# A change to a kernel

A Trainium2 kernel in Tile. Each change is traced through the code before it is run; then its result is given, and at the end why.

## The inputs

From the reference program:

~~~python
D_MODEL = 1024
BATCH = 1
SEQ = 256
DEPTH = 2
DEC_BATCH = 8
DEC_SEQ = 1
PAST_LEN = 256
PAGE_SIZE = 128
HEAD_DIM = 64
D_SB = D_MODEL // 2
D_RWKV = D_MODEL // 2
N_HEADS_SB = D_SB // HEAD_DIM
N_HEADS_RWKV = D_RWKV // HEAD_DIM
RANK_DECAY = D_MODEL // 16
RANK_ICLR = D_MODEL // 16
RANK_GATE = D_MODEL // 8
SB_COLS = 3 * D_SB
RWKV_SPLITS = [D_RWKV, 2 * D_RWKV, 3 * D_RWKV, 3 * D_RWKV + RANK_DECAY, 3 * D_RWKV + RANK_DECAY + RANK_ICLR]
RWKV_COLS = 3 * D_RWKV + RANK_DECAY + RANK_ICLR + RANK_GATE
IN_COLS = SB_COLS + RWKV_COLS
Q_BLOCK = 128
SB_BIAS_LO = -7.0
SB_BIAS_HI = -4.0
S5_GROUP = 16
S5_GROUPS = D_MODEL // S5_GROUP
S5_STATE = 64
D_FF = ((8 * D_MODEL // 3 + 127) // 128) * 128
N_EVEN = (DEPTH + 1) // 2
N_ODD = DEPTH // 2
DN_ALPHA = (2.0 * DEPTH) ** 0.25
DN_BETA = (8.0 * DEPTH) ** -0.25
LN_EPS = 1e-5
GN_EPS = 64e-5
kernel_name = 'hybrid_sb_rwkv7_s5_macaron_deepnorm_step'
_first_inputs = setup_inputs
_narrow_inputs = setup_inputs
~~~

The reference program's inputs, by name, type and shape:

~~~text
x_prompt: float32 [1, 256, 1024]
x_sample: float32 [8, 1, 1024]
cache_k_sb: float32 [1, 20, 128, 8, 64]
cache_v_sb: float32 [1, 20, 128, 8, 64]
page_table: int32 [8, 2]
state_wkv: float32 [1, 8, 8, 64, 64]
state_shift: float32 [1, 8, 1792]
state_s5: float32 [1, 8, 64, 64, 2]
ln_g: float32 [2, 3, 1024]
ln_b: float32 [2, 3, 1024]
ffn1_wg: float32 [2, 1024, 2816]
ffn1_wu: float32 [2, 1024, 2816]
ffn1_wd: float32 [2, 2816, 1024]
ffn2_wg: float32 [2, 1024, 2816]
ffn2_wu: float32 [2, 1024, 2816]
ffn2_wd: float32 [2, 2816, 1024]
w_in_even: float32 [1, 1024, 3328]
w_out_even: float32 [1, 1024, 1024]
sb_bias: float32 [1, 8]
mu_shift: float32 [1, 1792]
w0: float32 [1, 512]
w_w2: float32 [1, 64, 512]
a0: float32 [1, 512]
w_a2: float32 [1, 64, 512]
w_g2: float32 [1, 128, 512]
k_k: float32 [1, 512]
k_a: float32 [1, 512]
r_k: float32 [1, 8, 64]
gn_g: float32 [1, 512]
gn_b: float32 [1, 512]
lam_re: float32 [1, 64, 64]
lam_im: float32 [1, 64, 64]
log_dt: float32 [1, 64]
b_re: float32 [1, 64, 64, 16]
b_im: float32 [1, 64, 64, 16]
c_re: float32 [1, 64, 16, 64]
c_im: float32 [1, 64, 16, 64]
d_skip: float32 [1, 1024]
w_glu_out: float32 [1, 1024, 1024]
w_glu_gate: float32 [1, 1024, 1024]
~~~

## The kernel

This version passes the check below. Parts that the changes do not touch are left out, as marked.

~~~python
import math
from contextlib import ExitStack, contextmanager
import numpy as np
import concourse.bass as bass
import concourse.tile as tile
from concourse import mybir
F32 = mybir.dt.float32
F32R = mybir.dt.float32r
BF16 = mybir.dt.bfloat16
I32 = mybir.dt.int32
AF = mybir.ActivationFunctionType
ALU = mybir.AluOpType
AX = mybir.AxisListType
PSUM = bass.MemoryType.PSUM
DRAM = bass.MemoryType.DRAM
NP = 256
NB = 8
NT = NP + NB
NO = NT + 2
D = 1024
KD = 8
# ... lines 22 to 54 left out
def constants():
    c = np.zeros((128, NCST), np.float32)
    p = np.arange(128)[:, None]
    f = np.arange(128)[None, :]
# ... lines 59 to 61 left out
    c[:, C_GRAM:C_GRAM + 128] = np.where(f < 64, t > p % 64, t >= p % 64)
# ... lines 63 to 68 left out
    for i in range(6):
        w = 2 ** i
        t = np.arange(64)[None, :]
# ... lines 72 to 74 left out
    c[:, C_SCAN:C_SCAN + NP:64] = 0.0
    c[:, C_SCAN + NP:C_SCAN + NT] = 0.0
    c[:, C_HEAD:C_HEAD + 8] = (p % 32 == np.arange(8)[None, :])
    f = np.arange(64)[None, :]
    c[:, C_DM:C_DM + 64] = (p % 64 == f)
    f = np.arange(128)[None, :]
    c[:, C_CEN:C_CEN + 128] = (p == f) - (p // 64 == f // 64) / 64.0
    return c
def select():
    p, i, g = np.arange(128)[:, None, None], np.arange(4)[None, :, None], np.arange(32)[None, None, :]
    return (p == 4 * g + i).astype(np.float32)
def gu(layer, f, first):
    o = []
    if first:
        for k in range(KD):
            for m in range(G1):
                o += [(f + "_wg", layer, k, m), (f + "_wu", layer, k, m)]
    for m in range(G1 if first else 0, KF):
# ... lines 93 to 96 left out
def even_order():
    o = [("w_in_even", 0, k, m) for k in range(KD) for m in FIRST_IN]
    o += [("w_in_even", 0, k, m) for m in NEXT_IN + LAST_IN for k in range(KD)]
    o += [("w_out_even", 0, k, m) for m in range(KD) for k in range(4)]
# ... lines 101 to 106 stand in the diff
    o = []
    for k in range(KD - 1):
        o += glu(k, range(GG))
    for k in range(KD - 1):
        o += glu(k, [GG])
    for k in range(KD - 1, KD):
        o += glu(k, range(GG + 1))
    for m in range(GG + 1, KD):
# ... lines 115 to 121 left out
    at, sizes = [0], [2, 4] + [2 * G1] * (KD - 1)
    while at[-1] < n:
        at.append(min(n, at[-1] + (sizes.pop(0) if sizes else BPC)))
    return at
# ... lines 126 to 133 stand in the diff
        self.cur = 0
        self.next_load = 0
        self.next_split = 0
# ... lines 137 to 147 stand in the diff
        raw = self.raws.pop(0)
        w = (self.at[c + 1] - self.at[c]) * 128
        wh = self.w_p.tile([128, BPC * 128], F32R, tag="wh", name="wh")
        wl = self.w_p.tile([128, BPC * 128], F32R, tag="wl", name="wl")
        nc.scalar.copy(wh[:, :w], raw[:, :w])
        nc.vector.tensor_tensor(out=wl[:, :w], in0=raw[:, :w], in1=wh[:, :w], op=ALU.subtract)
        self.tiles[c] = (wh, wl)
    def take(self, key):
        assert self.order[self.pos] == key, (self.order[self.pos], key)
        if self.pos == self.at[self.cur + 1]:
            self.cur += 1
        c, b = self.cur, self.pos - self.at[self.cur]
        while self.next_load < min(c + 1 + self.ahead, self.n):
            self.load(self.next_load)
            self.next_load += 1
        while self.next_split < min(c + 1 + SPLIT * (not self.hold), self.n):
            self.split(self.next_split)
            self.next_split += 1
        self.pos += 1
        if b == 0:
            self.tiles.pop(c - 1, None)
        wh, wl = self.tiles[c]
        return wh[:, b * 128:(b + 1) * 128], wl[:, b * 128:(b + 1) * 128]
class Trunk:
    def __init__(self, ctx, tc, a, order):
        self.tc, self.nc, self.a = tc, tc.nc, a
        nc = self.nc
        def pool(n, b, **k):
            return ctx.enter_context(tc.tile_pool(name=n, bufs=b, **k))
        self.const = pool("const", 1)
        self.xp = pool("xp", 1)
# ... lines 179 to 185 stand in the diff
        self.turn = [self.const.tile([128, 32], F32, name=n) for n in ("turn_c", "turn_s", "turn_m")]
        self.last = []
        self.eps = self.const.tile([128, 4], F32, name="eps")
        nc.vector.memset(self.eps[:, 0:1], LN_EPS)
        nc.vector.memset(self.eps[:, 1:2], GN_EPS)
        nc.vector.memset(self.eps[:, 3:4], -0.5 * GN_EPS)
        nc.scalar.activation(self.eps[:, 2:3], self.eps[:, 0:1], AF.Silu)
        self.ones = self.cst[:, C_ONES:C_ONES + 128]
        self.ident = self.cst[:, C_ID:C_ID + 128]
    def load(self):
        nc, a = self.nc, self.a
        self.new_x()
        for k0, k1 in ((0, 1), (1, 2), (2, 4), (4, 8)):
            nc.scalar.dma_start(out=self.xn[:, k0:k1, :], in_=a["x"][:, k0:k1, :])
# ... lines 200 to 215 left out
    def ps(self, shape, name, tag="mm"):
        g = self.groups[tag].pop(0)
        self.groups[tag].append(g)
        t = self.psum.tile([128, 512], F32, tag=g, name=name, bufs=BANKS[g])
        n = int(np.prod(shape[1:]))
        t = t[:shape[0], :n]
        if len(shape) == 3:
            t = t.rearrange("p (a b) -> p a b", b=shape[2])
        elif len(shape) == 4:
            t = t.rearrange("p (a b c) -> p a b c", b=shape[2], c=shape[3])
        return t
    def block(self, ps, key, xh, xl, start, stop):
        wh, wl = self.ws.take(key)
        mm = self.nc.tensor.matmul
        mm(ps, lhsT=wh, rhs=xh, start=start, stop=False)
        mm(ps, lhsT=wh, rhs=xl, start=False, stop=False)
        self.last_mm = mm(ps, lhsT=wl, rhs=xh, start=False, stop=stop)
    @contextmanager
    def behind(self):
        with ExitStack() as c:
            for i in self.last:
                c.enter_context(self.tc.issue_after(i.ins))
            yield
    def advance(self):
        with self.tc.issue_after(self.last_v.ins):
            next(self.side, None)
    def new_r(self, ln, raw=True, tmp=None, pool=False):
        nc = self.nc
        self.r = self.xp.tile([128, KD, NT], F32, tag="r", name="r")
        self.raw = raw
        self.dk = tmp or (lambda: self.sp.tile([128, NT], F32, tag="h", name="dk"))
        self.add = (nc.gpsimd if pool else nc.vector).tensor_tensor
        if raw:
            self.rh = self.xp.tile([128, KD, NO], F32R, tag="rh", name="rh")
            self.rl = self.xp.tile([128, KD, NO], F32R, tag="rl", name="rl")
            s = slice(ln * 16, ln * 16 + 16)
# ... lines 252 to 255 left out
    def put_r(self, ln, m, ps, base=None):
        nc = self.nc
        mm = nc.tensor.matmul
        tt = nc.vector.tensor_tensor
        r = self.r[:, m, :]
        H = 2
# ... lines 262 to 266 left out
        if self.raw:
# ... lines 268 to 270 left out
        elif 1 < m < H:
            tt(out=self.acc, in0=self.acc, in1=r, op=ALU.add)
        if m == H - 1:
            mu = self.ps([128, NT], "mu", "ms")
            mm(mu, lhsT=self.ones, rhs=self.acc, start=True, stop=True)
            self.nmu = self.xp.tile([128, NT], F32, tag="mu", name="nmu")
            nc.scalar.activation(self.nmu, mu, AF.Copy, scale=-float(KD // H))
            nc.vector.scalar_tensor_tensor(out=self.acc, in0=self.nmu, scalar=float(H), in1=self.acc, op0=ALU.mult, op1=ALU.add)
        for k in () if m < H - 1 else range(H) if m < H else [m]:
            d = self.dk()
            tt(out=d, in0=self.r[:, k, :], in1=self.nmu, op=ALU.add)
# ... lines 282 to 288 left out
            else:
                if k >= H:
# ... lines 291 to 293 left out
        if self.raw:
# ... lines 295 to 297 left out
    def table(self, func, after):
        with self.tc.issue_after(after.ins):
            self.nc.scalar.activation(self.eps[:, 2:3], self.eps[:, 0:1], func)
    def stats(self):
        nc = self.nc
        tt = nc.vector.tensor_tensor
        d2 = self.sp.tile([128, NT], F32, tag="fixt", name="d2", bufs=3)
        nc.scalar.activation(d2, self.dl, AF.Square)
        self.rstd = self.xp.tile([128, NT], F32, tag="rstd", name="rstd")
# ... lines 307 to 320 stand in the diff
        if split:
            self.split_block(k)
    def unit(self, k):
        t = self.r[:, k, :]
        self.nc.vector.tensor_tensor(out=t, in0=t, in1=self.rstd, op=ALU.mult)
        return t
    def split_block(self, k):
        nc = self.nc
        nc.scalar.copy(self.xh[:, k, :], self.xn[:, k, :])
# ... lines 330 to 337 left out
    def fix(self, ps):
# ... lines 339 to 342 left out
        nc.vector.scalar_tensor_tensor(out=t, in0=self.nmu, scalar=c[:, 0:1], in1=ps[:, :NT], op0=ALU.mult, op1=ALU.add)
        nc.vector.tensor_tensor(out=t, in0=t, in1=self.rstd, op=ALU.mult)
        return t, c[:, 1:2]
    def ffn(self, layer, f, ln_in, ln_out, raw=True):
        nc = self.nc
        with ExitStack() as ctx:
            first = ln_in is None
            self.banks(mm="AABBBC", ms="D", aux="D")
            hp = ctx.enter_context(self.tc.tile_pool(name="hp", bufs=1))
# ... lines 352 to 354 left out
            ps = [self.ps([128, NO if raw_in else NT], f"raw{i}") for i in range(2 * G1)]
# ... lines 356 to 362 left out
            def gate(m, pg, pu):
# ... lines 364 to 366 left out
                nc.vector.scalar_tensor_tensor(out=h, in0=sg, scalar=0.5, in1=pu, op0=ALU.mult, op1=ALU.mult)
                self.last = [nc.scalar.copy(hh[:, m, :], h), self.last_mm]
                self.last_v = nc.vector.tensor_tensor(out=hl[:, m, :], in0=h, in1=hh[:, m, :], op=ALU.subtract)
                return last
            if not raw_in:
                for m in range(G1):
                    gate(m, ps[2 * m], ps[2 * m + 1])
                with self.tc.issue_after(self.last_v.ins):
# ... lines 375 to 392 left out
            for m in range(G1, KF):
                pg = self.ps([128, NT], "pg")
                pu = self.ps([128, NT], "pu")
                for ps, w in ((pg, "_wg"), (pu, "_wu")):
                    for k in range(KD):
                        self.block(ps, (f + w, layer, k, m), self.xh[:, k, :], self.xl[:, k, :], k == 0, k == KD - 1)
                last = gate(m, pg, pu)
# ... lines 400 to 403 left out
            self.new_r(ln_out, raw)
            for m in range(KD):
# ... lines 406 to 410 left out
                self.ws.hold = m == KD - 2
                if first and m == KD - 2:
                    for _ in self.side:
                        pass
            self.stats()
    def even(self, ln_in, ln_out):
        with ExitStack() as ctx:
            self.rw = ctx.enter_context(self.tc.tile_pool(name="rw", bufs=1))
# ... lines 419 to 427 left out
    def in_proj(self, mb, ps, raw):
        nc, a = self.nc, self.a
        if raw:
            t, bias = self.fix(ps)
            src, kw = t, dict(bias=bias)
        else:
            src, kw = ps[:, :NT], {}
        if mb < WR:
            which, m = divmod(mb, 4)
            dst = (self.q_t, self.k_t, self.v_t)[which][:, m, :]
            nc.scalar.activation(dst, src, AF.Identity, scale=0.125 if which == 0 else 1.0, **kw)
# ... lines 439 to 442 left out
        nc.scalar.activation(pb[:, 1:], src, AF.Identity, **kw)
        nc.gpsimd.tensor_copy(self.sh_out[:, i, :], pb[:, NP:NP + 1 + NB])
        df = self.tw([128, NT], "df", tag="pb", bufs=4)
        nc.gpsimd.tensor_tensor(out=df[:, :NP], in0=pb[:, 0:NP], in1=pb[:, 1:NP + 1], op=ALU.subtract)
        nc.gpsimd.tensor_tensor(out=df[:, NP:], in0=self.sh_in[:, i, :], in1=pb[:, NP + 1:], op=ALU.subtract)
        if mb == WDA:
            dst = self.wda
        elif mb == WGD:
# ... lines 451 to 454 left out
    def _even(self, ctx, ln_in, ln_out):
        nc, a, cst = self.nc, self.a, self.cst
        mm = nc.tensor.matmul
        raw = ln_in is not None
# ... lines 459 to 469 left out
        nc.scalar.dma_start(out=pt, in_=a["pages"].to_broadcast([128, 16]))
# ... lines 471 to 488 left out
        self.banks(mm="A", rk="B", sa="C", at="D", ms="D")
        ps = [self.ps([128, NO], f"raw{i}", t) for i, t in enumerate(("rk", "rk", "rk", "at", "at", "mm"))]
# ... lines 491 to 501 left out
        next(prep)
        self.r_t = self.slot([128, 4, NT], "r_t")
        for mb in NEXT_IN:
            next(prep, None)
            for _ in self.proj(mb):
                pass
        for _ in prep:
# ... lines 509 to 519 left out
        while self.stage < 1:
            next(side)
        self.last = [self.last_mm]
        for i, _ in enumerate(self.rwkv_inverse()):
            if self.stage < 3:
                next(side)
            if i < BURST:
                next(side)
            if i >= 4 and i % 3 == 2:
                next(tokens, None)
            if i > 5 and (i % 2 or i > 24):
                next(samples, None)
        while self.stage < 3:
            next(side)
        for _ in tokens:
            pass
        gate = self.rwkv_gate()
        for i, _ in enumerate(self.rwkv_chain(bone)):
            next(gate, None)
            next(side, None)
            next(side, None)
            if i % 2:
                next(states, None)
            next(samples, None)
        for _ in states:
            next(side, None)
            next(samples, None)
        for c in range(3):
            self.split_out(self.YT, 4, slice(c * 64, c * 64 + 64))
        nc.vector.tensor_copy(self.YT[:, :, NP:NT], self.ys)
        self.rwkv_out(3, bone)
        self.split_out(self.YT, 4, slice(192, NT))
        for _ in samples:
            next(side, None)
        for _ in side:
            pass
        self.new_r(ln_out, tmp=lambda: self.tmp([128, NT], "dk"), pool=True)
        for m in range(KD):
            self.ws.hold = m == KD - 1
# ... lines 559 to 563 left out
    def other_half(self, bone, sbb, idb, nmb):
# ... lines 565 to 577 left out
        for s in (slice(0, 128), slice(128, NP)):
# ... lines 579 to 582 left out
        self.split_out(self.q_t, 0, slice(NP, NT))
# ... lines 584 to 596 left out
        ps = self.ps([128, NT], "pi")
# ... lines 598 to 604 left out
    def load_exp_ln(self):
        return self.nc.scalar.add_instruction(mybir.InstLoadActFuncSet(
            act_func_set_id=EXP_LN, name=self.nc.get_next_instruction_name(), engine=mybir.EngineType.Activation, ins=[], outs=[]))
    def rwkv_first(self, lora, hv):
        nc = self.nc
        mm = nc.tensor.matmul
# ... lines 611 to 635 left out
        mm = nc.tensor.matmul
# ... lines 637 to 736 left out
    def rwkv_inverse(self):
        nc, cst = self.nc, self.cst
        mm = nc.tensor.matmul
        H = [slice(0, 64), slice(64, 128)]
# ... lines 741 to 747 left out
        S = [slice(0, 8), slice(8, 16)]
# ... lines 749 to 780 left out
    def rwkv_chain(self, bone):
        nc = self.nc
        mm = nc.tensor.matmul
        H = [slice(0, 64), slice(64, 128)]
        GB, GK, XT, BT, KT, VT = self.GB, self.GK, self.XT, self.BT, self.KT, self.VT
        self.YT = self.slot([128, 4, NT], "YT")
        S = None
        for c in range(4):
# ... lines 789 to 798 left out
            pu = self.ps([128, 4, 64], "pU", "rk")
# ... lines 800 to 818 left out
            py = self.ps([128, 4, 64], "pY", "rk")
# ... lines 820 to 842 left out
        mm = nc.tensor.matmul
# ... lines 844 to 848 left out
        mm(yc, lhsT=self.cst[:, C_CEN:C_CEN + 128], rhs=self.YT[:, :, s], start=True, stop=True)
# ... lines 850 to 854 left out
        mm(pv, lhsT=bone, rhs=sq, start=True, stop=True)
# ... lines 856 to 860 left out
        nc.scalar.activation(x, pv, AF.Identity, scale=-0.5 / 64, bias=self.eps[:, 3:4])
# ... lines 862 to 872 left out
    def attention(self, sbb, idb, nmb):
        nc, cst = self.nc, self.cst
        mm = nc.tensor.matmul
# ... lines 876 to 880 left out
        def scores(h):
            m, H = h // 2, slice(h % 2 * 64, h % 2 * 64 + 64)
# ... lines 883 to 896 left out
        def values(h):
            m, H = h // 2, slice(h % 2 * 64, h % 2 * 64 + 64)
# ... lines 899 to 933 left out
        mm = nc.tensor.matmul
# ... lines 935 to 965 left out
    def sample_values(self, idx):
        nc, cst, a = self.nc, self.cst, self.a
        mm = nc.tensor.matmul
        z, sp = self.z_s, self.sp_s
        pc = self.ps([128, NB, 2, 8], "pc", "sa")
        mm(pc, lhsT=cst[:, C_TRI:C_TRI + 128], rhs=sp, start=True, stop=False)
# ... lines 972 to 979 left out
        def load(e):
            vp[e] = self.page([128, 512], "vp")
            nc.gpsimd.indirect_dma_start(out=vp[e], out_offset=None, in_=a["cache_v"],
                                         in_offset=bass.IndirectOffsetOnAxis(ap=idx[:, e:e + 1], axis=0))
        for e in range(4):
            load(e)
        for g in range(2):
            for i in range(8):
# ... lines 988 to 991 left out
                with self.tc.issue_after(self.anchor.ins):
# ... lines 993 to 997 left out
            nc.vector.tensor_tensor(out=t.rearrange("p (h d) -> p h d", d=64), in0=po.rearrange("p (h d) -> p h d", d=64),
                                    in1=hd[:, :, None].to_broadcast([128, 8, 64]), op=ALU.mult)
            nc.vector.tensor_reduce(out=oc[:, g, :], in_=t.rearrange("p (h d) -> p d h", d=64), axis=AX.X, op=ALU.add)
            yield
        pt = self.ps([128, 128], "pst", "sa")
        mm(pt, lhsT=oc.rearrange("p g d -> p (g d)"), rhs=self.ident, is_transpose=True, start=True, stop=True)
        for g in range(2):
            for h2 in range(2):
                i = pt[g * 64:g * 64 + 64, :].rearrange("p (b r) -> p r b", b=4)[:, h2:8:2, :]
                nc.scalar.copy(self.q_t[h2 * 64:h2 * 64 + 64, :, NP + 4 * g:NP + 4 * g + 4], i)
    def sample_rwkv(self):
        nc, cst, a = self.nc, self.cst, self.a
        mm = nc.tensor.matmul
# ... lines 1011 to 1015 left out
        nc.scalar.copy(st, pv)
        sd = self.dram.tile([6, NB, 512], F32, tag="sd", name="sd")
# ... lines 1018 to 1028 left out
        bj = lambda i: x[:, i, None, :].to_broadcast([128, 8, 64])
# ... lines 1030 to 1033 left out
        S = load(0)
        for h in range(4):
            s = slice(8 * h, 8 * h + 8)
            f = slice(512 * h, 512 * h + 512)
            nS = load(h + 1) if h < 3 else None
            bi = lambda v: v[:, s, None].to_broadcast([128, 8, 64])
            t = self.tw([128, 8, 64], "ss", bufs=2)
            nc.vector.tensor_tensor(out=t, in0=S, in1=bj(4), op=ALU.mult)
            nc.vector.tensor_reduce(out=sa[:, s], in_=t, axis=AX.X, op=ALU.add)
# ... lines 1043 to 1051 left out
            nc.vector.tensor_reduce(out=ys[:, s], in_=t, axis=AX.X, op=ALU.add)
# ... lines 1053 to 1055 left out
        py = self.ps([128, 32], "psy", "rk")
        for g in range(4):
            mm(py[32 * g:32 * g + 32, :], lhsT=ys, rhs=cst[:, C_SEL + 32 * g:C_SEL + 32 * g + 32], start=True, stop=True)
        self.ys = self.sp.tile([128, 4, NB], F32, tag="fixt", name="yts", bufs=3)
        nc.scalar.copy(self.ys, py.rearrange("p (m b) -> p m b", b=NB))
    def complex(self, scr):
        nc = self.nc
        Q = 32
# ... lines 1064 to 1086 left out
    def s5_first(self, scr):
        nc, a, cst = self.nc, self.a, self.cst
        mm = nc.tensor.matmul
        Q, SL, SR = 32, 4, 8
# ... lines 1091 to 1145 left out
        with self.tc.issue_after(nc.gpsimd.tensor_copy(sm("x"), dt[:, 0]).ins):
# ... lines 1147 to 1193 left out
        self.gxd = self.dram.tile([128, Q, 2, 64], F32, name="gxd")
        self.kd = kd = self.dram.tile([Q, 2, 16, 64], F32, name="kd")
# ... lines 1196 to 1198 left out
        gxs = [scr.tile([128, SL, 2, 16, 5], F32, name=f"gx{s}") for s in range(Q // SL)]
        for s in range(Q // SL + LAG):
            if s < Q // SL:
                q = slice(s * SL, s * SL + SL)
                cG, bG = cb_[:, q, 0], cb_[:, q, 1]
                bv = bb[:, s, :SL * 32].rearrange("p (q r c) -> p q r c", r=2, c=16)
                cb = lambda v: v[:, q, None].to_broadcast([128, SL, 16])
                cmul_b((bv[:, :, 0], bv[:, :, 1]), (cb(wv[3][0]), cb(wv[3][1])), (bG[:, :, 0], bG[:, :, 1]), [128, SL, 16])
                gx = gxs[s]
                nc.gpsimd.tensor_copy(gx[:, :, 0, :, 0], cG[:, :, 0])
                ts(out=gx[:, :, 1, :, 0], in0=cG[:, :, 1], scalar1=-1.0, scalar2=None, op0=M)
                sh = [128, SL, 16, 4]
                cc = lambda r: cG[:, :, r, :, None].to_broadcast(sh)
                pp = lambda t: t[:, :, q].rearrange("p k q -> p q k")[:, :, None, :].to_broadcast(sh)
                cmul_b((gx[:, :, 0, :, 1:5], gx[:, :, 1, :, 1:5]), (cc(0), cc(1)), (pp(ap[:, :, 0]), pp(ap[:, :, 1])), sh, pp(nai))
            if s == 10:
                self.wd = wd = self.dram.tile([4, 2, Q, 2, 64], F32, name="wd")
                wt = t_([128, 2, 2, 64], "wt")
                with self.behind():
                    for i in range(2):
# ... lines 1219 to 1221 left out
                        nc.scalar.copy(wt[:, i], ps)
                        for j in range(2):
                            nc.gpsimd.dma_start(out=wd[2 * i + j].rearrange("g q r p -> (q r) g p"), in_=wt[64 * j:64 * j + 64, i])
            if s >= LAG:
                with self.behind():
                    e = s - LAG
                    gx = gxs[e]
                    gc = t_([128, SL, 2, 16, 4], "gc")
                    nc.scalar.copy(gc, gx[:, :, :, :, 1:5])
                    nc.sync.dma_start(out=self.gxd[:, e * SL:(e + 1) * SL], in_=gc.rearrange("p q r c i -> p q r (c i)"))
                    pk = self.ps([128, SL // 2, 64], "pk", "aux")
                    for i in range(SL):
                        for g in range(2):
                            o = 32 * (g + 2 * (i % 2))
                            for r in range(2):
                                c0 = (i * 2 + r) * 16
                                mm(pk[o:o + 32, i // 2, :].rearrange("p (i c) -> p c i", i=4),
                                   lhsT=bb[g * 64:g * 64 + 64, e, c0:c0 + 32], rhs=gx[g * 64:g * 64 + 64, i, r, :, 0:4],
# ... lines 1240 to 1242 left out
                    nc.scalar.copy(kt[:, e % 4 * SL // 2:(e % 4 + 1) * SL // 2], pk)
# ... lines 1244 to 1251 left out
        ab = lambda r: pw[0][r][:, :, None].to_broadcast(sb)
        cmul_b((as0[:, 0], as0[:, 1]), (ab(0), ab(1)), (s0[:, 0], s0[:, 1]), sb)
        self.as0d = self.dram.tile([128, 2, Q, NB], F32, name="as0d")
        nc.gpsimd.dma_start(out=self.as0d, in_=as0)
        yield
    def s5_second(self, pool, scr):
        nc, a, cst = self.nc, self.a, self.cst
        Q, SL, SR = 32, 4, 8
        self.FT = FT = pool.tile([128, Q, 2, 64], F32, name="FT")
        self.T = T = pool.tile([128, Q, 64], F32, name="T")
        self.s0 = pool.tile([128, 2, Q, NB], F32, name="s0")
        self.as0 = pool.tile([128, 2, Q, NB], F32, name="as0")
        self.sel = pool.tile([128, 4, 32], F32, name="sel")
        t_, cmul, cmul_b = self.complex(scr)
        tt = nc.gpsimd.tensor_tensor
        M, A_, S_ = ALU.mult, ALU.add, ALU.subtract
        wd, kd = self.wd, self.kd
        co, si, rho4 = self.turn
        us = scr.tile([128, 6, 2, Q], F32, name="us")
        anchor = nc.gpsimd.tensor_copy(us[:, 0, 0], self.rstd[:, :Q])
        with self.tc.issue_after(anchor.ins):
            nc.gpsimd.dma_start(out=self.s0, in_=a["s5_in"])
            nc.gpsimd.dma_start(out=self.as0, in_=self.as0d)
            nc.gpsimd.dma_start(out=self.sel, in_=a["sel"])
        for g in range(2):
            for j in range(4):
                src = wd[j, g].rearrange("q r p -> (q r p)")[None]
                with self.tc.issue_after(anchor.ins):
                    nc.gpsimd.dma_start(out=FT[g * 64 + j:g * 64 + 64:4].rearrange("p q r c -> p (q r c)"),
                                        in_=src.to_broadcast([16, Q * 128]))
        self.rotd = self.dram.tile([128, Q // 4, 3, 4, 64], F32, name="rotd")
        uv = [(us[:, i, 0], us[:, i, 1]) for i in range(6)]
        nc.vector.tensor_copy(us[:, 0, 0], co)
        nc.vector.tensor_copy(us[:, 0, 1], si)
# ... lines 1286 to 1288 left out
        for s in range(Q // SR):
            q = slice(s * SR, s * SR + SR)
            rot = T.rearrange("p q f -> p (q f)")[:, :SR * 192].rearrange("p (s r q c) -> p s r q c", s=SR // 4, r=3, q=4)
            q4 = lambda v: v[:, q].rearrange("p (s q) -> p s q", q=4)[:, :, :, None]
            with self.tc.issue_after(anchor.ins):
                nc.gpsimd.memset(rot[:, :, 0, :, 0:1], 1.0)
                nc.gpsimd.memset(rot[:, :, 1:3, :, 0:1], 0.0)
                nc.gpsimd.tensor_copy(rot[:, :, 2, :, 1:64], q4(rho4).to_broadcast([128, SR // 4, 4, 63]))
            for lv in range(6):
                k = 2 ** lv
                shp = [128, SR // 4, 4, k]
                ub = lambda r: q4(uv[lv][r]).to_broadcast(shp)
# ... lines 1301 to 1306 left out
        for s in range(Q // SL):
            q = slice(s * SL, s * SL + SL)
            bF = t_([128, SL, 2, 64], "bF", 2)
            with self.tc.issue_after(anchor.ins):
                nc.gpsimd.dma_start(out=bF, in_=a["bF"][:, q])
            F0, F1, b0, b1 = FT[:, q, 0], FT[:, q, 1], bF[:, :, 0], bF[:, :, 1]
            u, v, x = (t_([128, SL, 64], n) for n in ("fu", "fv", "kt"))
            tt(out=u, in0=F0, in1=b0, op=M)
            tt(out=v, in0=F1, in1=b1, op=M)
            tt(out=x, in0=F0, in1=b1, op=M)
            tt(out=F0, in0=u, in1=v, op=S_)
            tt(out=u, in0=F1, in1=b0, op=M)
            tt(out=F1, in0=x, in1=u, op=A_)
            yield
        nc.gpsimd.memset(T, 0.0)
        for g in range(2):
            for j in range(4):
                nc.gpsimd.dma_start(out=T[g * 64 + j:g * 64 + 64:4, :, j * 16:64],
                                    in_=kd[:, g, :, 0:64 - j * 16].rearrange("q c f -> c q f"))
        dU = scr.tile([128, Q], F32, name="dU")
        with self.tc.issue_after(anchor.ins):
# ... lines 1328 to 1330 left out
        for s in range(Q // SL):
            q = slice(s * SL, s * SL + SL)
            u = t_([128, SL, 64], "fu")
            tt(out=u, in0=dm[:, None, :].to_broadcast([128, SL, 64]), in1=dU[:, q, None].to_broadcast([128, SL, 64]), op=M)
            ci = lambda t: t.rearrange("p q (c i) -> p q c i", i=4)
            tt(out=ci(u), in0=ci(u), in1=T[:, q].rearrange("p q (i c) -> p q c i", i=4), op=A_)
            nc.gpsimd.tensor_copy(T[:, q], u)
            if s % 2:
                yield
    def odd(self, ln_in, ln_out):
        nc, a = self.nc, self.a
        mm = nc.tensor.matmul
        Q = 32
        H = [slice(0, 64), slice(64, 128)]
        with ExitStack() as ctx:
            self.banks(mm="BBBC", fb="A", yb="D", ms="D")
            p = ctx.enter_context(self.tc.tile_pool(name="s5", bufs=1))
            tabs = {}
            def tables(k, e):
                rot = p.tile([128, 3, 4, 64], F32, tag="rot", name="rot", bufs=3)
                e.dma_start(out=rot, in_=self.rotd[:, k])
                gx = p.tile([128, 4, 2, 64], F32, tag="gx", name="gx", bufs=3)
                e.dma_start(out=gx, in_=self.gxd[:, 4 * k:4 * k + 4])
                tabs[k] = rot, gx
            for k in range(3):
                tables(k, nc.sync)
            U = p.tile([128, Q, 80], F32, name="U")
            us = p.tile([128, KD, 4, 80], F32, name="us")
            s_out = self.as0
            p_out = p.tile([128, Q, 2], F32, name="p_out")
            usd = self.dram.tile([D, 4, 80], F32, name="usd")
            self.new_x(split=False)
            nc.gpsimd.memset(us[:, :, :, 0:8], 0.0)
            nc.gpsimd.memset(us[:, :, :, 72:80], 0.0)
            for k in range(KD):
                t = self.unit(k)
# ... lines 1367 to 1378 stand in the diff
            glu = [self.ps([128, NT], f"glu{i}") for i in range(2 * GG)]
            pair = gelu = None
            def tt(o, x, y, op, e=nc.vector):
                e.tensor_tensor(out=o, in0=x, in1=y, op=op)
            def tl(name, w=64):
                return p.tile([128, 4, w], F32, tag="tl", name=name, bufs=16)
            def states(k):
                nonlocal pair
                q = slice(4 * k, 4 * k + 4)
# ... lines 1388 to 1395 stand in the diff
                ct, st, R4 = rot[:, 0], rot[:, 1], rot[:, 2]
                m1, m2, m3, m4 = tl("m1"), tl("m2"), tl("m3"), tl("m4")
                fr, fi = f[0][:, :, 0:64], f[1][:, :, 0:64]
                tt(m1, fr, ct, ALU.mult)
# ... lines 1400 to 1415 left out
                ST = p.tile([128, 4, 2, 73], F32, tag="ST", name="ST", bufs=3)
                nc.gpsimd.memset(ST[:, :, :, 8:9], 0.0)
                nc.gpsimd.tensor_copy(ST[:, :, :, 0:8], self.s0[:, :, q].rearrange("p r q b -> p q r b"))
                tt(ST[:, :, 0, 9:73], n1, n2, ALU.subtract)
                tt(ST[:, :, 1, 9:73], n3, n4, ALU.add, nc.gpsimd)
                nc.gpsimd.tensor_copy(p_out[:, q], ST[:, :, :, 72])
                tabs[k] = ST, gx
            zs = {}
            def readout(k):
                nonlocal pair, gelu
# ... lines 1426 to 1437 stand in the diff
                    if k + 3 < KD:
                        tables(k + 3, nc.scalar)
            def gates(k):
                nonlocal pair
                z = self.ps([128, 4, 72], "z", "yb")
                for j in range(4):
                    for i in range(4):
                        pair = mm(z[32 * i:32 * i + 32, j, :], lhsT=self.sel[:, j, :], rhs=zs[k][:, i, :], start=True, stop=True)
                zh, zl = self.xh[:, k, :], self.xl[:, k, :]
                j4 = lambda t: t[:, :NP].rearrange("p (j c) -> p j c", j=4)
                nc.scalar.copy(j4(zh), z[:, :, 8:72])
                nc.scalar.copy(zh[:, NP:], z[:, 0, 0:8])
                nc.vector.tensor_tensor(out=j4(zl), in0=z[:, :, 8:72], in1=j4(zh), op=ALU.subtract)
                nc.vector.tensor_tensor(out=zl[:, NP:], in0=z[:, 0, 0:8], in1=zh[:, NP:], op=ALU.subtract)
            def gate_blocks(ks, ms):
                for k in ks:
                    for m in ms:
                        for i, w in enumerate(("w_glu_out", "w_glu_gate")):
                            with self.tc.issue_after(pair.ins):
                                self.block(glu[2 * m + i], (w, 0, k, m), self.xh[:, k, :], self.xl[:, k, :], k == 0, k == KD - 1)
                            yield
# ... lines 1459 to 1477 stand in the diff
            run(gate_blocks([KD - 1], range(GG + 1)))
            nc.sync.dma_start(out=a["s_s5"], in_=s_out)
            nc.sync.dma_start(out=a["p_s5"], in_=p_out)
            self.new_r(ln_out, tmp=lambda: tl("dk", 72).rearrange("p q c -> p (q c)")[:, :NT])
            for m in range(KD):
                if m <= GG:
# ... lines 1484 to 1495 left out
                nc.vector.tensor_tensor(out=h[:, :NP].rearrange("p (c j) -> p j c", j=4),
                                        in0=t[:, :NP].rearrange("p (j c) -> p j c", j=4),
                                        in1=po[:, :NP].rearrange("p (j c) -> p j c", j=4), op=ALU.mult)
                nc.vector.tensor_tensor(out=h[:, NP:], in0=t[:, NP:], in1=po[:, NP:], op=ALU.mult)
                self.put_r(ln_out, m, h)
            self.stats()
def trunk(tc, a, order):
    nc = tc.nc
    with ExitStack() as ctx:
        t = Trunk(ctx, tc, a, order)
        t.load()
        with tc.tile_pool(name="s5f", bufs=1) as scr:
# ... lines 1508 to 1510 left out
        with tc.tile_pool(name="s5p", bufs=1) as keep:
            with tc.tile_pool(name="s5s", bufs=1) as scr:
# ... lines 1513 to 1515 left out
                for _ in t.side:
# ... lines 1517 to 1527 left out
def _columns(x):
    return x.T.reshape(x.shape[1] // 128, 128, -1).transpose(1, 0, 2)
def _rows(x):
    return x.transpose(2, 1, 0).reshape(x.shape[2], -1)
def _weights(inp, order):
    at = chunks(len(order))
    o = np.zeros((len(at) - 1, BPC, 128, 128), np.float32)
    c = 0
    v = {}
    for i, (name, layer, k, m) in enumerate(order):
# ... lines 1538 to 1543 left out
def _vectors(inp):
    ln = np.stack([inp["ln_g"].reshape(6, 8, 128), inp["ln_b"].reshape(6, 8, 128)], -1)
    cols = [ln.transpose(2, 0, 1, 3).reshape(128, 96), inp["mu_shift"][0].reshape(14, 128).T]
    for name in ("w0", "a0", "k_k", "k_a", "r_k", "gn_g", "gn_b"):
        cols.append(inp[name][0].reshape(4, 128).T)
    return np.concatenate(cols, 1)
def _s5(inp):
    def pairs(v):
        return np.moveaxis(v.reshape((32, 2, 64) + v.shape[2:]), 0, 2).reshape((128, 32) + v.shape[2:])
    dt = np.broadcast_to(inp["log_dt"][0][:, None], (64, 64))
    b = np.stack([inp["b_re"][0], inp["b_im"][0]], 1).reshape(32, 2, 2, 64, 16)
    c = np.stack([inp["c_re"][0], inp["c_im"][0]], 1).reshape(32, 2, 2, 16, 64)
    d = inp["d_skip"][0].reshape(32, 32).T
    return {
        "lam": np.stack([pairs(inp["lam_re"][0]), pairs(inp["lam_im"][0]), pairs(dt)], 1),
        "bF": np.repeat(b.transpose(1, 4, 0, 2, 3).reshape(32, 32, 2, 64), 4, axis=0),
        "cbG": np.stack([c.transpose(1, 4, 0, 2, 3).reshape(128, 32, 2, 16),
                         b.transpose(1, 3, 0, 2, 4).reshape(128, 32, 2, 16)], 2),
        "dU": np.repeat(d, 4, axis=0),
        "s5_in": inp["state_s5"][0].reshape(8, 32, 2, 64, 2).transpose(2, 3, 4, 1, 0).reshape(128, 2, 32, 8),
    }
def host_inputs(inp, order):
    x = np.concatenate([inp["x_prompt"][0], inp["x_sample"][:, 0]])
    state = inp["state_wkv"][0].reshape(8, 8, 2, 32, 64).transpose(2, 0, 1, 3, 4)
    ins = {
        "w": _weights(inp, order), "x": _columns(x), "cst": constants(), "sel": select(), "vec": _vectors(inp),
        "lora": np.concatenate([inp["w_w2"][0], inp["w_a2"][0]]), "g2": inp["w_g2"][0],
        "shift": _columns(inp["state_shift"][0]), "sb_bias": np.broadcast_to(inp["sb_bias"][0], (128, 8)),
# ... lines 1572 to 1575 left out
    ins.update(_s5(inp))
    return {k: np.ascontiguousarray(v) for k, v in ins.items()}
def host_outputs(o):
# ... lines 1579 to 1585 left out
    return (y[None, :NP], y[NP:, None], k[None, None, :NP], v[None, None, :NP], pw, sh[None, :1], p5,
            k[None, NP:, None], v[None, NP:, None], sw, sh[None, 1:], s5)
def kernel(**inputs):
    import concourse.bacc as bacc
    from concourse.bass_utils import run_bass_kernel_spmd
    order = weight_order()
    ins = host_inputs({k: np.asarray(v) for k, v in inputs.items()}, order)
    nc = bacc.Bacc("TRN2", target_bir_lowering=False, num_devices=1)
    a = {k: nc.dram_tensor("in_" + k, v.shape, mybir.dt.from_np(v.dtype), kind="ExternalInput").ap()
         for k, v in ins.items()}
    for k, shape in _OUTS.items():
        a[k] = nc.dram_tensor("out_" + k, shape, F32, kind="ExternalOutput").ap()
    with tile.TileContext(nc) as tc:
        trunk(tc, a, order)
    r = run_bass_kernel_spmd(nc, [{"in_" + k: v for k, v in ins.items()}], core_ids=[0])
    o = {k: r.results[0]["out_" + k] for k in _OUTS}
    return tuple(np.ascontiguousarray(v) for v in host_outputs(o))
~~~

## The check

Each version is built for the chip and then run in the instruction-level simulator with its race detector on. The run must end, and the outputs must be finite and agree with the reference within bounds. A version can fail by a data race, a semaphore race, a deadlock, NaN or inf, wrong values, a read of memory that it has not written, or a refusal by the build. The simulator fills memory that was never written with NaN and refuses most reads of bytes that still belong to an earlier tile. Tile gives a tile its slot at its first write; tiles of one tag take their slots in the order in which the code first writes them, while other ready work may be reordered; a deadlock over slots is found when the kernel is built. The race detector takes semaphore waits and drains, with what follows from them, as order. Queue order serves between TensorE's matmuls and transposes, except in the row-tile case below; on another engine it does not order a compute instruction's write after an earlier compute instruction's read, whatever the distance. It also counts as data races, when nothing orders them, two engines on one PSUM bank and 32-partition quadrant, reads included; two matmuls from different row tiles of one tiling mode into one bank and quadrant; and two Pool instructions in which different Q7 cores both read or both write the same 16 partitions, the cores being counted from each operand's start partition. A wait on an engine's compute instruction covers its earlier compute instructions. Most reads of SBUF or PSUM bytes last written under another tensor's name are refused, padding included.

## Change 1, to the kernel above

~~~diff
--- before.py
+++ after.py
@@ -101,6 +101,7 @@
     o += [("w_out_even", 0, k, m) for m in range(KD) for k in range(4, 8)]
     return o
 GG = 2
+F0, F1, FI, BK, BN = 5, 3, (0,), 3, 8
 def odd_order():
     def glu(k, ms):
         return [(w, 0, k, m) for m in ms for w in ("w_glu_out", "w_glu_gate")]
@@ -126,8 +127,8 @@
 SPLIT = 3
 BANKS = dict(A=2, B=3, C=1, D=2)
 class Stream:
-    def __init__(self, nc, dram, order, raw_p, w_p, ahead):
-        self.nc, self.dram, self.order = nc, dram, order
+    def __init__(self, tc, dram, order, raw_p, w_p, ahead):
+        self.tc, self.nc, self.dram, self.order = tc, tc.nc, dram, order
         self.raw_p, self.w_p, self.ahead = raw_p, w_p, ahead
         self.at = chunks(len(order))
         self.n = len(self.at) - 1
@@ -137,11 +138,15 @@
         self.pos = 0
         self.tiles, self.raws = {}, []
         self.hold = False
+        self.after = None
     def load(self, c):
         nc = self.nc
         w = (self.at[c + 1] - self.at[c]) * 128
         raw = self.raw_p.tile([128, BPC * 128], F32, tag="raw", name="raw")
-        nc.sync.dma_start(out=raw[:, :w], in_=self.dram[c, :, :w])
+        with ExitStack() as e:
+            if self.after:
+                e.enter_context(self.tc.issue_after(self.after.ins))
+            nc.sync.dma_start(out=raw[:, :w], in_=self.dram[c, :, :w])
         self.raws.append(raw)
     def split(self, c):
         nc = self.nc
@@ -179,7 +184,7 @@
         self.sp = pool("sp", 2)
         self.dram = pool("dr", 1, space=DRAM)
         self.psum = pool("ps", 1, space=PSUM)
-        self.ws = Stream(nc, a["w"], order, pool("raw", 3), pool("w", 4), 3)
+        self.ws = Stream(tc, a["w"], order, pool("raw", 3), pool("w", 4), 3)
         self.cst = self.const.tile([128, NCST], F32, name="cst")
         self.vec = self.const.tile([128, NVEC], F32, name="vec")
         self.side = iter(())
@@ -307,14 +312,14 @@
         self.last_v = tt(out=self.rstd, in0=self.var, in1=d2, op=ALU.subtract)
         nc.scalar.activation(self.rstd, self.rstd, AF.Sqrt, bias=self.eps[:, 0:1])
         tt(out=self.nmu, in0=self.nmu, in1=self.dl, op=ALU.subtract)
-        self.center(0, nc.vector)
+        self.center(0, 1, nc.vector)
         nc.vector.reciprocal(out=self.rstd, in_=self.rstd)
         self.ws.hold = False
-        for k in range(2, KD, 2):
-            self.center(k, nc.gpsimd)
-    def center(self, k, e):
-        d = self.r[:, k:k + 2, :]
-        e.tensor_tensor(out=d, in0=d, in1=self.nmu[:, None, :].to_broadcast([128, 2, NT]), op=ALU.add)
+        for k0, k1 in ((1, 2), (2, 4), (4, 6), (6, 8)):
+            self.center(k0, k1, nc.gpsimd)
+    def center(self, k0, k1, e):
+        d = self.r[:, k0:k1, :]
+        e.tensor_tensor(out=d, in0=d, in1=self.nmu[:, None, :].to_broadcast([128, k1 - k0, NT]), op=ALU.add)
     def norm_block(self, ln, k, split=True):
         nc = self.nc
         nc.scalar.activation(self.xn[:, k, :], self.unit(k), AF.Identity, scale=self.g(ln, k), bias=self.b(ln, k))
@@ -1367,12 +1372,20 @@
                 kw = dict(scale=self.g(ln_in, k), bias=self.b(ln_in, k))
                 nc.scalar.activation(us[:, k, :, 8:72], t[:, :NP].rearrange("p (c j) -> p j c", j=4), AF.Identity, **kw)
                 nc.scalar.activation(us[:, k, 0, 0:8], t[:, NP:], AF.Identity, **kw)
-                nc.gpsimd.tensor_copy(us[:, k, 3, 72:80], us[:, k, 0, 0:8])
-                if k in (0, 1, 3, 5, 7):
-                    k0 = k if k < 2 else k - 1
+                if k == 0:
+                    nc.scalar.activation(us[:, k, 3, 72:80], t[:, NP:], AF.Identity, **kw)
+                else:
+                    nc.gpsimd.tensor_copy(us[:, k, 3, 72:80], us[:, k, 0, 0:8])
+                if k == 0:
+                    for i in range(4):
+                        nc.sync.dma_start(out=U[:, i, :], in_=us[32 * i:32 * i + 32, 0])
+                elif k % 2:
+                    k0 = max(k - 1, 1)
                     d = usd[k0 * 128:(k + 1) * 128]
                     nc.sync.dma_start(out=d.rearrange("(k p) j t -> p k (j t)", p=128), in_=us[:, k0:k + 1].rearrange("p k j t -> p k (j t)"))
-                    nc.scalar.dma_start(out=U[:, 4 * k0:4 * k + 4, :], in_=d.rearrange("(q g) j t -> (g j) q t", g=32))
+                    read = nc.sync.dma_start(out=U[:, 4 * k0:4 * k + 4, :], in_=d.rearrange("(q g) j t -> (g j) q t", g=32))
+                    if k == 1:
+                        self.ws.after = read
             for k in range(KD):
                 nc.scalar.activation(self.xn[:, k, :], self.r[:, k, :], AF.Identity, scale=self.g(ln_in, k), bias=self.b(ln_in, k))
             self.new_h()
@@ -1388,8 +1401,8 @@
                 rot, gx = tabs[k]
                 f = [self.ps([128, 4, 72], "f", "fb") for r in range(2)]
                 for r in range(2):
-                    if k > 5 or r:
-                        next(fill, None)
+                    if k > F0 or r:
+                        fill()
                     for i in range(4):
                         for h in H:
                             pair = mm(f[r][h, i, :], lhsT=self.FT[h, 4 * k + i, r, :], rhs=U[h, 4 * k + i, 8:80], start=True, stop=True)
@@ -1426,12 +1439,14 @@
                 ST, gx = tabs[k]
                 py = self.ps([128, 4, 72], "py", "yb")
                 for i in range(4):
-                    if i == 0 or i == 2 and k > 3:
-                        next(fill, None)
                     for h in H:
-                        mm(py[h, i, :], lhsT=self.T[h, 4 * k + i, :], rhs=U[h, 4 * k + i, 0:72], start=True, stop=False)
+                        mm(py[h, i, :], lhsT=self.T[h, 4 * k + i, :], rhs=U[h, 4 * k + i, 0:72], start=i == 0, stop=False)
+                for i in range(4):
+                    if i in FI or i == 2 and k > F1:
+                        fill()
+                    for h in H:
                         mm(py[h, i, :], lhsT=gx[h, i, 0, :], rhs=ST[h, i, 0, 0:72], start=False, stop=False)
-                        pair = mm(py[h, i, :], lhsT=gx[h, i, 1, :], rhs=ST[h, i, 1, 0:72], start=False, stop=True)
+                        pair = mm(py[h, i, :], lhsT=gx[h, i, 1, :], rhs=ST[h, i, 1, 0:72], start=False, stop=i == 3)
                 zs[k] = tl("zu", 72)
                 g = gelu = nc.scalar.activation(zs[k], py, AF.Gelu_apprx_tanh)
                 with self.tc.issue_after(g.ins):
@@ -1459,19 +1474,27 @@
             def run(blocks):
                 for _ in blocks:
                     pass
-            fill = iter(())
+            def fill(n=1):
+                nonlocal free
+                n = min(n, free) if begun else 0
+                for _ in range(n):
+                    next(blocks)
+                free -= n
+            blocks = gate_blocks(range(KD - 1), range(GG))
+            free, begun = 0, False
             for k in range(KD + 1):
                 if k < KD:
                     states(k)
                 if k > 1:
                     gates(k - 2)
-                if k == 4:
-                    fill = gate_blocks(range(KD - 1), range(GG))
-                    for _ in range(4 * GG):
-                        next(fill)
+                    free += 2 * GG
+                if k == BK:
+                    begun = True
+                    fill(BN)
+                    self.ws.after = None
                 if k:
                     readout(k - 1)
-            run(fill)
+            run(blocks)
             glu += [self.ps([128, NT], f"glu{i}", "fb") for i in range(2)]
             run(gate_blocks(range(KD - 1), [GG]))
             gates(KD - 1)
~~~

### Trace

1. The hunks in order.
 - New globals `F0, F1, FI, BK, BN = 5, 3, (0,), 3, 8`.
 - `Stream` takes `tc` and gains `after`. `load` may place its SP DMA behind `after` (tag "raw", 3 slots).
 - The constructor call passes `tc`.
 - `stats`/`center`: block 0 goes to VectorE, and blocks 1, 2-3, 4-5, 6-7 go to Pool, on `r` and `nmu`.
 - `odd`, input part: for k=0, ACT writes `us[:, 0, 3, 72:80]` and four SP DMAs go `us` to `U`. For the rest, write and read of `usd` are both on SP, and `ws.after` is set at k=1.
 - `states`: the fill condition uses `F0` and calls `fill()`.
 - `readout`: all T matmuls come first, with start only at i==0 and stop only at i==3, in a `py` bank (group D).
 - Driver loop: the counters `free` and `begun`, with the blocks begun at k==3.

2. Names. `s5_second` assigns `F0, F1, b0, b1 = ...` locally, so the globals do not reach it. In `odd`, `k > F0` is `k > 5` as before and `k > F1` is `k > 3` as before. `fill` declares `nonlocal free`, and `free, begun = 0, False` is assigned in `odd` before the first call. `blocks` inside `fill` is the variable of `odd`; the parameter of `run` is separate. All of these resolve.

3. Can the SP edge in `load` close a cycle? `self.after` is `read`, an SP DMA, and the load is on SP too, so this is a same-queue edge. `after` is set at k=1 of the input loop. The first `take` afterwards is in `fill(BN)` at k==3, and `self.ws.after = None` follows. `read` waits for the `usd` write, which waits for `us` block 1, which waits for `unit(1)`. That needs `rstd` and Pool's `center(1, 2)`, neither of which needs a later weight. The loads behind it feed only gate blocks. Earlier loads have `raw` slots whose splits are already traced: with the current chunk at c, load c+3 needs the slot of chunk c, which was split. There is no cycle. Each gate block also nests `issue_after(pair.ins)`, but that acts only on TensorE instructions.

4. `center`. The ranges (0,1), (1,2), (2,4), (4,6), (6,8) cover all eight blocks once. The broadcast shape is `[128, k1 - k0, NT]`, matching `self.r[:, k0:k1, :]`. Pool operands are SBUF on all 128 partitions, so each core stays in its own 16. `unit(1)` on VectorE now reads what Pool wrote, and Tile generates that wait.

5. Block 0 of `us`. ACT writes `[:, 0, :, 8:72]`, `[:, 0, 0, 0:8]` and now `[:, 0, 3, 72:80]`; Pool's memsets filled columns 0:8 and 72:80 of all j. Each source row of 80 is therefore written. The new ACT write overlaps the memset, a dependency Tile tracks. Its value is the same affine of `t[:, NP:]` that the Pool copy would have carried, and source and output are both 8 wide.

6. The four DMAs. The source `us[32 * i:32 * i + 32, 0]` is [32, 4, 80]; the destination `U[:, i, :]` is [128, 80]. Both hold 10240 elements. Is the order right? The general path gives `"(q g) j t -> (g j) q t"`: row 32q+g, slot j goes to partition 4g+j, column q. Walking the source flat gives g, then j, then t; walking the destination flat gives partition 4g+j, then t. With i=q these agree: partition 5 of `U[:, 2]` is us partition 65, j=1 on both paths.
 Does either side step partitions in a later dim? The source's later dims are j (step 80) and t (step 1) within a partition, and the destination has the partition alone in dim 0. The Trainium skill's DMA page takes the engine count from the slowest dim of each side separately (here 32 and 128, so 16) and reports DRAM to DRAM runs with the dims split differently. Whether the builder demands equal shapes at `dma_start` is not in the printed lines. The other printed calls use equal shapes, so this stays a residual risk of refusal.

7. The other blocks. k=1: `k0 = max(0, 1) = 1`, rows 128:256, `U[:, 4:8]`. k=3: k0=2, rows 256:512, `U[:, 8:16]`. k=5 and k=7 continue to 512:768 with `U[:, 16:24]` and 768:1024 with `U[:, 24:32]`. With block 0 giving columns 0..3, all 32 columns of `U` are written. Rows 0:128 of `usd` are neither written nor read. The queue alone does not order the read after the write, but `usd` is a Tile tensor and the overlap gets a semaphore wait. SP then blocks on that wait, and the next write behind it needs only `us`. No producer of `us` waits on a later SP entry.

8. PSUM flags in `readout`. `py` is 4 x 72 = 288 fp32 columns, one bank. Half 0 writes quadrants 0-1 and half 1 writes quadrants 2-3. At i=0 each half's T matmul has start=True and clears the bits of the whole bank on its own two quadrants. At i=1 start=False meets clear bits at columns 72..143, so it overwrites and sets them; i=2 and i=3 do the same. The gx matmuls then find set bits in every column and add. No later start lands in the bank before the Gelu read. Had each i kept start=True, the T partials of earlier i would have lost their bits before gx; `start=i == 0` avoids that. Stop only at i=3 has no effect on the data in the Trainium skill's PSUM page.

9. Could an i=1 T matmul go before the i=0 start? For k=0 the four `U` columns come from four DMAs, so readiness may differ. Tile keeps bank-level dependencies, and two TensorE instructions in one bank get queue order, so the traced order holds. Row tiles: half 0 uses rows 0-63 into partitions 0-63, half 1 rows 64-127 into partitions 64-127. They never share a quadrant.

10. Foreign matmuls between T and gx. `fill()` writes `glu` tiles, which come from `mm="BBBC"`. That is four banks of B and C, while `py` and `z` use D and `f` uses A. A start there clears only its own bank. The order of first writes in D is unchanged: z(k-2), then py(k-1), two slots, each drained by ACT/DVE before reuse. The allocation order of "tl" tiles is unchanged too.

11. The fill count. `gate_blocks(range(7), range(2))` yields 28 blocks, 4 per k, and each `gates` adds 4 to `free`.
 - k=2: gates(0), free 4, not begun.
 - k=3: gates(1), free 8; `fill(8)` takes blocks for k=0 and 1, whose `xh`/`xl` are traced; free 0. readout(2) takes min(1, 0) = 0.
 - k=4: states takes 0; gates(2) gives 4; readout(3) leaves 3.
 - k=5: states leaves 2; gates(3) gives 6; readout(4) takes two, leaving 4.
 - k=6: states leaves 2; gates(4) gives 6; readout leaves 4. k=7: 2, then 6, then 4.
 - k=8: gates(6) gives 8; readout(7) leaves 6, and `run(blocks)` finishes them.
 No block is traced before its `xh`, and `next` never meets StopIteration. The key order (k, m, out then gate) equals `odd_order`, so the assert in `take` holds.

12. Slots for weights. Splits run to c+2, so three chunks are live in four `wh`/`wl` slots. Beginning one iteration earlier changes when they are traced, not that bound. Tiles of chunk c-1 are used only by blocks already traced, which depend on earlier gates only.

13. Weighing. No fault was found in order, flags, indices or coverage. The riskiest new access is the accumulation in `py` with one start per half, closed by `start=i == 0` clearing the whole bank on that half's quadrants. What remains open is the unequal-shape DMA into `U[:, i, :]`, which a builder check might refuse; its element order is right. The forecast is a pass.

Verdict before the run: it passes the check (chance of passing: 83 in 100).

### Result

The version passed the check.

## Why change 1 passed

A near version failed with a data race:

~~~text
PsumBankConflict: PSUM bank conflict (core 0): PE WRITE(pu_11338) and the earlier PE WRITE(pu_11338) both use PSUM bank 7, partitions 0-31, and nothing orders them: the earlier instruction is PE instruction #6677 and engine PE is only synchronized with PE instructions through #6673. PSUM collision: two Tensor Engine matmuls from different row tiles (stationary operands at SBUF partitions 0 and 32, tiling mode 32x128) write the same PSUM bank quadrant (partitions 0-127 and 0-127) without ordering. The PE array runs different row tiles of one tiling mode concurrently; on trn2 this is NRT error 1004 (PSUM_COLLISION) at 4 or more fp32 columns per matmul and silently wrong sums at 1-2 columns.
[cut]
~~~

From that version to this one (the hunks that bear on the fault; 9 others are left out):

~~~diff
--- before.py
+++ after.py
@@ -82,8 +82,6 @@
     return c
 def select():
-    p = np.arange(128)[:, None]
-    i, g = np.arange(128)[None, :] // 32, np.arange(128)[None, :] % 32
-    x = np.arange(131)[None, :]
-    return np.concatenate([p == 4 * g + i, x == 4 * (p % 32) + 3], axis=1).astype(np.float32)
+    p, i, g = np.arange(128)[:, None, None], np.arange(4)[None, :, None], np.arange(32)[None, None, :]
+    return (p == 4 * g + i).astype(np.float32)
 def gu(layer, f, first):
     o = []
@@ -1264,5 +1267,5 @@
         self.s0 = pool.tile([128, 2, Q, NB], F32, name="s0")
         self.as0 = pool.tile([128, 2, Q, NB], F32, name="as0")
-        self.sel = pool.tile([128, 259], F32, name="sel")
+        self.sel = pool.tile([128, 4, 32], F32, name="sel")
         t_, cmul, cmul_b = self.complex(scr)
         tt = nc.gpsimd.tensor_tensor
@@ -1372,18 +1375,16 @@
                 if k == 0:
                     nc.scalar.activation(us[:, k, 3, 72:80], t[:, NP:], AF.Identity, **kw)
-                    pu = self.ps([128, 4, 80], "pu", "yb")
+                else:
+                    nc.gpsimd.tensor_copy(us[:, k, 3, 72:80], us[:, k, 0, 0:8])
+                if k == 0:
                     for i in range(4):
-                        g = slice(32 * i, 32 * i + 32)
-                        for j in range(4):
-                            mm(pu[:, i, :], lhsT=self.sel[g, 131 - j:259 - j], rhs=us[g, k, j, :], start=j == 0, stop=j == 3)
-                    continue
-                nc.gpsimd.tensor_copy(us[:, k, 3, 72:80], us[:, k, 0, 0:8])
-                if k == 1:
-                    nc.scalar.copy(U[:, 0:4, :], pu)
-                if k in (1, 3, 5, 7):
-                    k0 = k if k < 2 else k - 1
+                        nc.sync.dma_start(out=U[:, i, :], in_=us[32 * i:32 * i + 32, 0])
+                elif k % 2:
+                    k0 = max(k - 1, 1)
                     d = usd[k0 * 128:(k + 1) * 128]
                     nc.sync.dma_start(out=d.rearrange("(k p) j t -> p k (j t)", p=128), in_=us[:, k0:k + 1].rearrange("p k j t -> p k (j t)"))
-                    nc.scalar.dma_start(out=U[:, 4 * k0:4 * k + 4, :], in_=d.rearrange("(q g) j t -> (g j) q t", g=32))
+                    read = nc.sync.dma_start(out=U[:, 4 * k0:4 * k + 4, :], in_=d.rearrange("(q g) j t -> (g j) q t", g=32))
+                    if k == 1:
+                        self.ws.after = read
             for k in range(KD):
                 nc.scalar.activation(self.xn[:, k, :], self.r[:, k, :], AF.Identity, scale=self.g(ln_in, k), bias=self.b(ln_in, k))
@@ -1439,10 +1440,12 @@
                 py = self.ps([128, 4, 72], "py", "yb")
                 for i in range(4):
-                    if i == 0 or i == 2 and k > 3:
-                        next(fill, None)
                     for h in H:
-                        mm(py[h, i, :], lhsT=self.T[h, 4 * k + i, :], rhs=U[h, 4 * k + i, 0:72], start=True, stop=False)
+                        mm(py[h, i, :], lhsT=self.T[h, 4 * k + i, :], rhs=U[h, 4 * k + i, 0:72], start=i == 0, stop=False)
+                for i in range(4):
+                    if i in FI or i == 2 and k > F1:
+                        fill()
+                    for h in H:
                         mm(py[h, i, :], lhsT=gx[h, i, 0, :], rhs=ST[h, i, 0, 0:72], start=False, stop=False)
-                        pair = mm(py[h, i, :], lhsT=gx[h, i, 1, :], rhs=ST[h, i, 1, 0:72], start=False, stop=True)
+                        pair = mm(py[h, i, :], lhsT=gx[h, i, 1, :], rhs=ST[h, i, 1, 0:72], start=False, stop=i == 3)
                 zs[k] = tl("zu", 72)
                 g = gelu = nc.scalar.activation(zs[k], py, AF.Gelu_apprx_tanh)
~~~

Block 0 of `U` is where it could most easily have broken. It needs rows regrouped from `us` partitions 32i+g and slot j to `U` partition 4g+j, column i. The passing version uses `nc.sync.dma_start(out=U[:, i, :], in_=us[32 * i:32 * i + 32, 0])`. It uses no PSUM, and both sides walk g, j, t in the same order.

The near version did this on TensorE. For each i it ran `mm(pu[:, i, :], lhsT=self.sel[g, 131 - j:259 - j], rhs=us[g, k, j, :], ...)` with `g = slice(32 * i, 32 * i + 32)`. The stationary operands start at partitions 0, 32, 64 and 96, so they are different row tiles, yet all write partitions 0-127 of one bank. The message names `pu`, starts 0 and 32, mode 32x128, and no order beyond the queue. The check's rule and the PSUM page agree that queue order does not serve there.

The passing kernel's `py` also uses two row halves, but `h` selects both operand rows and output partitions, so the halves share no quadrant. Its single start per half clears the bank's bits there. Later T matmuls overwrite their own columns, then the `gx` matmuls add.

On a chip. No chip run of this version is shown, and a pass in the simulator leaves that open.

The trace in hindsight. The forecast was right. Steps 6, 8 and 9 decided it: the DMA element order, the one start per half, and row halves that meet in no quadrant. Step 12 is false in "Splits run to c+2, so three chunks are live". With `SPLIT = 3`, `next_split < min(c + 1 + SPLIT * (not self.hold), self.n)` splits through c+3, so four chunks, c to c+3, fill the four `wh`/`wl` slots; the conclusion survives. Step 11's counts recount correctly: 22 blocks taken, 6 left of 28. The pass settles step 6's doubt: the build accepts the [32, 4, 80] source against the [128, 80] destination.

To carry over. When a partition regrouping moves between TensorE and DMA, check on the TensorE form that matmuls of one tiling mode with different stationary start partitions never write one bank and quadrant unordered, and on the DMA form that both sides walk elements in the same order.
